# A change to a kernel

A Trainium2 kernel in Tile. Each change is traced through the code before it is run; then its result is given, and at the end why.

## The inputs

From the reference program:

~~~python
D_MODEL = 1024
BATCH = 1
SEQ = 512
DEPTH = 1
DEC_BATCH = 1
DEC_SEQ = 64
PAST_LEN = 256
CHUNK = 64
Q_BLOCK = 128
EPS = 1e-6
SSD_HEADS = 8
SSD_HEAD_DIM = 64
SSD_WIDTH = SSD_HEADS * SSD_HEAD_DIM
SSD_GROUPS = 2
D_STATE = 128
CONV_W = 4
CONV_DIM = SSD_WIDTH + 2 * SSD_GROUPS * D_STATE
MLA_HEADS = 8
QK_NOPE = 64
QK_ROPE = 32
V_HEAD = 64
Q_LORA = 256
KV_LORA = 128
MLA_WIDTH = MLA_HEADS * V_HEAD
ROPE_BASE = 10000.0
MIX_WIDTH = SSD_WIDTH + MLA_WIDTH
S_Z = SSD_WIDTH
S_XBC = S_Z + CONV_DIM
S_DT = S_XBC + SSD_HEADS
S_Q = S_DT + Q_LORA
IN_PROJ = S_Q + KV_LORA + QK_ROPE
D_FF = -(-(8 * D_MODEL) // (3 * 256)) * 256
kernel_name = "hybrid_ssd_mla_streaming_step"
~~~

The reference program's inputs, by name, type and shape:

~~~text
x_prompt: float32 [1, 512, 1024]
x_sample: float32 [1, 64, 1024]
cache_mla_ckv: float32 [1, 1, 256, 128]
cache_mla_krope: float32 [1, 1, 256, 32]
state_ssm: float32 [1, 1, 8, 64, 128]
state_conv: float32 [1, 1, 3, 1024]
w_in: float32 [1, 1024, 1960]
w_uq: float32 [1, 256, 768]
w_uk: float32 [1, 128, 8, 64]
w_uv: float32 [1, 128, 8, 64]
w_out: float32 [1, 1024, 1024]
norm_mix: float32 [1, 1024]
q_norm: float32 [1, 256]
kv_norm: float32 [1, 128]
ssd_norm: float32 [1, 512]
conv_w: float32 [1, 4, 1024]
conv_b: float32 [1, 1024]
dt_bias: float32 [1, 8]
a_log: float32 [1, 8]
d_skip: float32 [1, 8]
norm_ffn: float32 [1, 1024]
w_gate: float32 [1, 1024, 2816]
w_up: float32 [1, 1024, 2816]
w_down: float32 [1, 2816, 1024]
norm_final: float32 [1024]
~~~

## The kernel

This version passes the check below. Parts that the changes do not touch are left out, as marked.

~~~python
from contextlib import ExitStack
import numpy as np
import concourse.bacc as bacc
import concourse.bass as bass
import concourse.tile as tile
from concourse import mybir
from concourse.bass_utils import run_bass_kernel_spmd
from concourse._compat import with_exitstack
F32 = mybir.dt.float32
F32R = mybir.dt.float32r
AF = mybir.ActivationFunctionType
ALU = mybir.AluOpType
AX = mybir.AxisListType.X
PSUM = bass.MemoryType.PSUM
DRAM = bass.MemoryType.DRAM
P = 128
D = 1024
KT = D // P
TP, TS = 512, 64
T = TP + TS
TH = T // 2
PAST = 256
NKEY = T + PAST
H = 8
LQ, LKV = 256, 128
NOPE, ROPE, HD = 64, 32, 64
DFF = 2816
FT = DFF // P
FH = FT // 2
EPS = 1e-6
SCALE = (NOPE + ROPE) ** -0.5
UPW = 3 + TP + 3 + TS
LAST = 18
BLOCKS = tuple(range(0, LAST - 1, 4))
C_NM, C_NF, C_NL, C_QN, C_KN, C_SN = 0, 8, 16, 24, 26, 27
C_CW, C_CB, C_DS, C_DB, C_AL, C_N = 31, 63, 71, 75, 83, 91
WT_XBC, WT_Z = 0, 8
SM_M = 48
ORDER_CONV = "c3 c6 D c0 c2 U K R c4 c1 c5 c7 Q"
ORDER_SSD = "z0 a4 e4 b4 a0 z2 z1 s4 e0 a1 e1 z3 b0 P g4 s0 a2 g0 b1 s1 v0 v1 e2 a3 e3 g1 p0 b2 q00 k00 k01 q01 p1 k11 s2 b3 s3 g3 g2 k10 q10"
ORDER_ATT = "q11 N S03 y0 y1 y2 S01 S02 S00 S04 S13 y3 T00 X t0 S12 S11 T02 T01 F0 S14 p2 q20 V0 k20 k21 q21 S23 S10 W0 p3 T11 S24 S22 q30 F2 T12 T10 S21 k30 q31 k31 F3 S20 t1 V1 W1 S33 S32 T20 S30 t2 T21 T22 S34 V2 W2 T32 S31 F4 F5 F7 T31 T30 t3 F6 W3 V3"
ORDER_FFN = "O0 O1 Q0 G0 O2 x0 O3 Q1 Q3 O5 x1 Q2 O4 Q4 O6 x2 O7 Q5 x3 Q7 Q6"
@with_exitstack
def hybrid_layer_kernel(ctx: ExitStack, tc: tile.TileContext, a, o):
    nc = tc.nc
    pe, act, dve, pool, sp = nc.tensor, nc.scalar, nc.vector, nc.gpsimd, nc.sync
    def open_pool(name, **kw):
        p = tc.tile_pool(name=name, reuse_waits="tile", **kw)
        return p, p.__enter__()
    def close(p):
        p.__exit__(None, None, None)
    cst = ctx.enter_context(tc.tile_pool(name="cst", bufs=1))
    tpool = ctx.enter_context(tc.tile_pool(name="tpool", bufs=7))
    wpool = ctx.enter_context(tc.tile_pool(name="wpool", bufs=8))
    midp = ctx.enter_context(tc.tile_pool(name="midp", bufs=1))
    cpool = ctx.enter_context(tc.tile_pool(name="cpool", bufs=5))
    a_, apool = open_pool("apool", bufs=4)
    y_, ypool = open_pool("ypool", bufs=4, side="right")
    dpool = ctx.enter_context(tc.tile_pool(name="dpool", bufs=1, space=DRAM))
    psA_, psA = open_pool("psA", bufs=2, space=PSUM)
    def slot(pl, tag, name, **kw):
        return pl.tile([P, 2, T], F32, tag=tag, name=name, **kw)
    def tmp(name, w=T):
        return tpool.tile([P, UPW], F32, tag="t", name=name)[:, :w]
    def halves(ap):
        return ap.rearrange("p (a b) -> p a b", a=2)
    par = cst.tile([P, C_N], F32, name="par")
    act.dma_start(par, a["par"])
    act.preload_act_table_set("natural_log_exp_and_others")
    ident = cst.tile([P, P], F32, name="ident")
    upper = cst.tile([P, P], F32, name="upper")
    ones = cst.tile([P, P], F32, name="ones")
    pool.memset(ones, 1.0)
    epsb = cst.tile([P, 1], F32, name="epsb")
    pool.memset(epsb, EPS)
    nepsb = cst.tile([P, 1], F32, name="nepsb")
    pool.memset(nepsb, -0.5 * EPS)
    def col(c):
        return par[:, c : c + 1]
    wout, win = [wpool], [wpool]
    def wslot(wp, name, dt=F32):
        return wp.tile([P, 1024], dt, tag="w", name=name)
    def split_weights(raw, name, wp=None):
        n = raw.shape[1]
        hi, lo = (wslot(wp or wout[0], f"{z}_{name}", F32R)[:, :n] for z in ("wh", "wl"))
        act.copy(hi, raw)
        dve.tensor_tensor(lo, raw, hi.bitcast(F32), ALU.subtract)
        return hi, lo
    def weights(src, n, name):
        raw = wslot(win[0], f"wr_{name}")
        sp.dma_start(raw[:, :n], src)
        return split_weights(raw[:, :n], name)
    def product(ps, terms, n, start=True, stop=True, m=P):
        last = len(terms) - 1
        for k, ((whi, wlo), (xhi, xlo)) in enumerate(terms):
            for i, (w, x) in enumerate(((whi, xhi), (whi, xlo), (wlo, xhi))):
                for hf in range(2):
                    pe.matmul(
                        ps[:m, hf, :n], w, x[:, hf * n : (hf + 1) * n],
                        start=start and k == 0 and i == 0, stop=stop and k == last and i == 2,
                    )
    def wk(w, k, m=P):
        return tuple(z[:, k * m : (k + 1) * m] for z in w)
    def hilo(s):
        r = s.bitcast(F32R)
        return r[:, 0], r[:, 1]
    def split_scaled(s, src, g):
        act.activation(s.bitcast(F32R)[:, 0], src, AF.Copy if g is None else AF.Identity, scale=1.0 if g is None else g)
        if g is None:
            dve.tensor_tensor(s.bitcast(F32R)[:, 1], src, s[:, 0], ALU.subtract)
        else:
            dve.scalar_tensor_tensor(s.bitcast(F32R)[:, 1], src, g, s[:, 0], ALU.mult, ALU.subtract)
    def sum_squares(ssq, src, first):
        if first:
            act.activation(ssq, src, AF.Square)
        else:
            q = tmp("sq", src.shape[1])
            act.activation(q, src, AF.Square)
            dve.tensor_tensor(ssq, ssq, q, ALU.add)
    def mm_tile(name):
        return psA.tile([P, 2, 512], F32, tag="mm", name=name)
    def channel_sums(ssq, ps):
        for hf in range(2):
            pe.matmul(ps[:, hf, :TH], ones, ssq[:, hf * TH : (hf + 1) * TH], start=True, stop=True)
        return ps
    def norm_steps(R, src, n, view=lambda z: z, eps=True):
        w = R.shape[1] if len(R.shape) == 2 else T
        y0, nv, u = (view(tmp(f"nr_{z}", w)) for z in "yvu")
        def first():
            act.activation(y0, src, AF.Ln, scale=1.0 / n, bias=epsb if eps else 0.0)
            dve.tensor_scalar(nv, src, -0.5 / n, -0.5 * EPS if eps else 0.0, ALU.mult, ALU.add)
            act.activation(y0, y0, AF.Exp, scale=-0.5)
            act.activation(u, y0, AF.Square)
        def second():
            dve.tensor_tensor(u, u, nv, ALU.mult)
            dve.scalar_tensor_tensor(R, u, 1.5, y0, ALU.add, ALU.mult)
        return first, second, nv
    def norm_half(R, src, n, view=lambda z: z):
        first, second, nv = norm_steps(R, src, n, view)
        first()
        second()
        return nv
    def norm_factor(R, ps, n):
        norm_half(halves(R), ps[:, :, :TH], n, halves)
    NF = 3
# ... lines 146 to 149 left out
    R1 = cst.tile([P, T], F32, name="R1")
    R1h = halves(R1)
    pss = [psS.tile([P, 2, 512], F32, name=f"ps_first{i}") for i in range(2)] + [mm_tile("ps_first2")]
# ... lines 153 to 155 left out
    xsd, bc, sz = (midp.tile([P, 4, T], F32, tag=z, name=z) for z in ("xsd", "bc", "sz"))
    xrs = []
    for k in range(KT):
# ... lines 159 to 161 left out
        wr = st.tile([P, NF * P], F32, tag="raw", name=f"wr_first{k}", bufs=KT)
        wh = st.tile([P, NF * P], F32R, tag="hi", name=f"wh_first{k}")
        wl = st.tile([P, NF * P], F32R, tag="lo", name=f"wl_first{k}")
# ... lines 165 to 178 left out
    ckv = ckp.tile([P, 2, NKEY], F32R, name="ckv")
    krall = ckp.tile([ROPE, NKEY], F32, name="krall")
    qk_, qkp = open_pool("qkp", bufs=1, side="right")
    qk_bufs = [
        (qkp.tile([100, 2, T], F32, name=f"qs{i}"), qkp.tile([100, 2, NKEY], F32, name=f"ks{i}")) for i in range(2)
# ... lines 184 to 210 left out
    def small_ps(tag, name):
        return psb.tile([P, 512], F32, tag=tag, name=name)
    def norm_ps():
        return psb.tile([P, 2, 512], F32, tag="nm", name="ps_norm", bufs=1)
    def steps(order, **do):
        for z in order.split():
            do[z[0]](*(int(i) for i in z[1:]))
    def in_tile(t, m=P):
        w = weights(a["w_in"][t][:, : KT * m], KT * m, f"in{t}")
        ps = mm_tile(f"ps_in{t}")
        product(ps, [(wk(w, k, m), xs[k]) for k in range(KT)], TH, m=m)
        return ps[:m, :, :TH]
    k1, k2, kr1, kr2, kt, qt0, qt1 = (
        rotp.tile([P, T], F32, name=z) for z in ("k1", "k2", "kr1", "kr2", "kt", "qt0", "qt1")
    )
    wsm = rotp.tile([P, KT, SM_M], F32, name="w_small")
# ... lines 227 to 236 left out
        cols = slice(hf * TH, (hf + 1) * TH)
# ... lines 238 to 258 left out
    NCH = 5
    NC8 = NCH * H
    g1 = lambda name, w=NC8: ckp.tile([P, w], F32, name=name)
    ch = lambda z: z.rearrange("p (c h) -> p c h", h=H)
    dt, e, s1, qq, acc = g1("dt"), g1("sp_e"), g1("sp_s"), g1("sp_q"), g1("sp_a")
    ea, dA, cum, ncum = g1("ea", H), g1("dA"), g1("cum"), g1("ncum")
    cumT = ckp.tile([NC8, P], F32, name="cumT")
    cumD = dpool.tile([NC8, P], F32, name="cumD")
    def step_sizes():
        pdt = small_ps("sc", "ps_dt")
        for c in range(NCH):
            n = P if c < 4 else TS
            pe.transpose(pdt[:n, c * 24 : c * 24 + 24], k1[0:24, c * P : c * P + n], ident[:24, :24])
        pool.memset(dt, 0.0)
        dv = pdt[:, : 24 * NCH].rearrange("p (c h) -> p c h", h=24)[:, :, 16:24]
        dve.tensor_copy(ch(dt)[:, :4], dv[:, :4])
# ... lines 275 to 278 left out
        act.preload_act_table_set("exp_and_others")
        dve.tensor_scalar(s1, e, 2.0, None, ALU.add)
        dve.reciprocal(s1, s1)
        dve.tensor_tensor(s1, s1, e, ALU.mult)
        dve.tensor_tensor(qq, s1, s1, ALU.mult)
        dve.tensor_scalar(acc, qq, 1.0 / 15, None, ALU.mult)
        for d in (13, 11, 9, 7, 5, 3):
            dve.scalar_tensor_tensor(acc, acc, 1.0 / d, qq, ALU.add, ALU.mult)
        dve.scalar_tensor_tensor(acc, acc, 1.0, s1, ALU.add, ALU.mult)
        dve.tensor_scalar(dt, dt, 0.0, None, ALU.max)
        dve.scalar_tensor_tensor(dt, acc, 2.0, dt, ALU.mult, ALU.add)
        pool.memset(dt[TS:, 4 * H :], 0.0)
        act.activation(ea, par[:, C_AL : C_AL + H], AF.Exp)
        dve.scalar_tensor_tensor(ch(dA), ch(dt), -1.0, ea.unsqueeze(1).to_broadcast([P, NCH, H]), ALU.mult, ALU.mult)
    def step_sums():
        pcum = small_ps("sc", "ps_cum")
        pe.matmul(pcum[:, :NC8], upper, dA, start=True, stop=True)
        dve.tensor_copy(cum, pcum[:, :NC8])
        dve.tensor_scalar(ncum, pcum[:, :NC8], -1.0, None, ALU.mult)
    def step_rows():
        pct = small_ps("sc", "ps_cumT")
        pe.transpose(pct[:NC8, :P], cum, ident)
        dve.tensor_copy(cumT, pct[:NC8, :P])
        pool.dma_start(cumD, cumT)
    hcw = cst.tile([P, 40], F32, name="hcw")
    dve.tensor_scalar(hcw, par[:, C_CW : C_CW + 40], 0.5, None, ALU.mult)
    hist = cst.tile([P, 8, 3], F32, name="hist")
    sp.dma_start(hist, a["state_convT"])
    nconv = cst.tile([P, 8, 6], F32, name="nconv")
    def conv_tile(t):
        ps = in_tile(WT_XBC + t)
        up = tmp(f"up{t}", UPW)
        pool.memset(up[:, 0:3], 0.0)
        act.copy(up[:, 3 + TP : 6 + TP], hist[:, t])
        dve.tensor_tensor(up[:, 3 : 3 + TH], ps[:, 0], R1[:, :TH], ALU.mult)
        dve.tensor_tensor(up[:, 3 + TH : 3 + TP], ps[:, 1, : TP - TH], R1[:, TH:TP], ALU.mult)
        dve.tensor_tensor(up[:, 6 + TP :], ps[:, 1, TP - TH :], R1[:, TP:], ALU.mult)
        pool.tensor_copy(nconv[:, t, 0:3], up[:, TP : TP + 3])
        pool.tensor_copy(nconv[:, t, 3:6], up[:, UPW - 3 :])
        n = UPW - 3
        acc = tmp(f"cacc{t}", n)
# ... lines 320 to 327 left out
    def k_rope():
        kr = (kr1, kr2)
        c16, s16 = cs[0:16, 0], cs[0:16, 1]
        for i, (f, g, op) in enumerate(((c16, s16, ALU.subtract), (s16, c16, ALU.add))):
            dve.tensor_tensor(kr[i][0:16], k1[0:16], f, ALU.mult)
            dve.tensor_tensor(kt[0:16], k2[0:16], g, ALU.mult)
            dve.tensor_tensor(kr[i][0:16], kr[i][0:16], kt[0:16], op)
            pool.dma_start(krall[i * 16 : i * 16 + 16, :T], kr[i][0:16])
        pool.dma_start(krall[:, T:], a["cache_kropeT"])
        pool.dma_start(o["kropeT"], krall[:, :T])
    rrp = []
    def q_rope():
        w = weights(a["w_uqr"], 512, "uqr")
        rr = []
        for i in range(2):
            ps = mm_tile(f"ps_qr{i}")
            product(ps, [(wk(w, 2 * i + k), cqn[k]) for k in range(2)], TH)
            rr.append(ps[:, :, :TH])
        c0, c1 = halves(cs[:, 0]), halves(cs[:, 1])
        s = slot(cpool, "c", "rrp")
        for i, (f, g, u, op) in enumerate(((c0, c1, qt0, ALU.subtract), (c1, c0, qt1, ALU.add))):
            dve.tensor_tensor(halves(s[:, i]), rr[0], f, ALU.mult)
            dve.tensor_tensor(halves(u), rr[1], g, ALU.mult)
            dve.tensor_tensor(s[:, i], s[:, i], u, op)
        rrp.append(s)
    steps(ORDER_CONV, c=conv_tile, D=step_sizes, U=step_sums, K=k_rope, R=step_rows, Q=q_rope)
    close(rw_)
    close(rot_)
    win[0] = wpool
    close(psB_)
    close(psA_)
    psQ_, psq = open_pool("psQ", bufs=3, space=PSUM)
    psH_, psh = open_pool("psH", bufs=2, space=PSUM)
    def bank(tag, name):
        return (psq if tag == "sc" else psh).tile([P, 512], F32, tag=tag, name=name, bufs={"sc": 3, "pp": 3, "hm": 2}[tag])
    def product_halves(terms, n, name, evac, hfs=(0, 1)):
        for hf in hfs:
            ps = bank("hm", f"{name}_{hf}")
            cols = slice(hf * n, (hf + 1) * n)
            for k, ((whi, wlo), (xhi, xlo)) in enumerate(terms):
                for i, (w, x) in enumerate(((whi, xhi), (whi, xlo), (wlo, xhi))):
                    pe.matmul(
                        ps[:, :n], w, x[:, cols], start=k == 0 and i == 0, stop=k == len(terms) - 1 and i == 2,
                    )
            evac(ps[:, :n], cols)
    def z_tile(t):
        w = weights(a["w_in"][WT_Z + t], 1024, f"z{t}")
        zh, th = tmp(f"zh{t}"), tmp(f"zt{t}")
        def evac(ps, cols):
            dve.scalar_tensor_tensor(zh[:, cols], ps, 0.5, R1[:, cols], ALU.mult, ALU.mult)
        product_halves([(wk(w, k), xs[k]) for k in range(KT)], TH, f"ps_z{t}", evac)
        act.activation(th, zh, AF.Tanh)
        dve.scalar_tensor_tensor(sz[:, t], th, 1.0, zh, ALU.add, ALU.mult)
    ssd_, sd = open_pool("ssd", bufs=2, side="right")
    hs = sd.tile([P, 512], F32, tag="hT", name="h_s0", bufs=3)
    sp.dma_start(hs, a["state_ssmT"])
    half, pre = {}, {}
    hT = {4: hs, 0: None}
    def chunk_a(c):
        L = P if c < 4 else TS
        t0 = c * P
        tk = slice(t0, t0 + L)
        cb = sd.tile([P, H, P], F32, tag="cumb", name=f"cumb{c}")
        sp.dma_start(cb, cumD[c * H : c * H + H].unsqueeze(0).to_broadcast([P, H, P]))
        el = sd.tile([P, H], F32, tag="el", name=f"el{c}")
        act.activation(el, cb[:, :, L - 1], AF.Exp)
        ecp = sd.tile([P, 4, P], F32, tag="ecp", name=f"ecp{c}")
        for j in range(2):
            src = cumD[c * H : c * H + H].rearrange("(a b) l -> a b l", b=2)[:, j]
            sp.dma_start(ecp[64 * j : 64 * j + 64], src.unsqueeze(0).to_broadcast([64, 4, P]))
        px = bank("sc", f"ps_x{c}")
        for t in range(4):
            pe.transpose(px[:L, t * P : t * P + P], xsd[:, t, tk], ident)
        xdt = sd.tile([P, 512], F32, tag="xdt", name=f"xdt{c}")
# ... lines 402 to 409 left out
        bt = sd.tile([P, 256], F32, tag="bt", name=f"bt{c}")
        act.copy(bt[:L], pb[:L, :256])
        half[c] = L, tk, cb, ecp, el, xdt, pb, bt
    def chunk_e(c):
        L, tk, cb, ecp, el, xdt, pb, bt = half.pop(c)
        pool.affine_select(
            out=cb[:L, :, :L], in_=cb[:L, :, :L], pattern=[[0, H], [1, L]], compare_op=ALU.is_ge, fill=-1e30,
            base=0, channel_multiplier=-1,
        )
        E = sd.tile([P, H, P], F32, tag="E", name=f"E{c}")
# ... lines 420 to 422 left out
        xw = sd.tile([P, 512], F32, tag="xw", name=f"xw{c}")
# ... lines 424 to 433 left out
    def chunk_b(c):
        L, tk, ecp, el, xdt, bt, xw, wts = pre[c]
        yv = xsd[:, :, tk]
        py = bank("pp", f"ps_y{c}")
# ... lines 438 to 444 left out
        for t in range(4):
            dve.scalar_tensor_tensor(
                xsd[:, t, tk], xsd[:, t, tk], col(C_DS + t), py[:, t * P : t * P + L], ALU.mult, ALU.add,
            )
        if hT[c] is not None:
            pi = bank("pp", f"ps_i{c}")
            for p in range(4):
# ... lines 452 to 454 left out
    def chunk_s(c):
# ... lines 456 to 460 left out
        hn = sd.tile([P, 512], F32, tag="hT", name=f"h_{c}", bufs=3)
        if h is None:
            act.copy(hn, pst)
        else:
            hv = lambda z: z.rearrange("p (h q) -> p h q", h=H)
            dve.tensor_tensor(hv(hn), hv(h), el.unsqueeze(2).to_broadcast([P, H, HD]), ALU.mult)
            dve.tensor_tensor(hn, hn, pst, ALU.add)
# ... lines 468 to 473 left out
    def gate(c):
        L = P if c < 4 else TS
        tk = slice(c * P, c * P + L)
        yv = xsd[:, :, tk]
        dve.tensor_tensor(yv, yv, sz[:, :, tk], ALU.mult)
        q = tmp(f"ysq{c}", 4 * L).rearrange("p (t l) -> p t l", t=4)
        act.activation(q, yv, AF.Square)
        ps = bank("pp", f"ps_g{c}")[:, :L]
        for t in range(4):
            pe.matmul(ps, ones, q[:, t], start=t == 0, stop=t == 3)
        act.copy(ssy[:, tk], ps)
    KTILES = [(i * P, P) for i in range(4)] + [(TP, TS), (T, P), (T + P, P)]
# ... lines 486 to 500 left out
    def pair_proj(p):
# ... lines 502 to 507 left out
        if p < 2:
            sp.dma_start(ks[64:96], krall.unsqueeze(1).to_broadcast([ROPE, 2, NKEY]))
        def evac_q(ps, cols):
            for j in range(2):
                (dve.tensor_copy if j else act.copy)(qs[0:64, j, cols], ps[64 * j : 64 * j + 64])
        def evac_k(ps, cols):
            for j in range(2):
                act.copy(ks[0:64, j, cols], ps[64 * j : 64 * j + 64])
# ... lines 516 to 520 left out
    def table():
        act.preload_act_table_set("natural_log_exp_and_others")
    pairs = dict(p=pair_proj, q=lambda p, hf: qk_steps[p][0](hf), k=lambda p, hf: qk_steps[p][1](hf))
    steps(ORDER_SSD, z=z_tile, a=chunk_a, e=chunk_e, b=chunk_b, s=chunk_s, g=gate, v=v_tiles, P=table, **pairs)
    sp.dma_start(o["convT"], nconv)
    close(ssd_)
    att_, ap_ = open_pool("att", bufs=1, side="right")
    prs, pts = {}, {}
    def soft(p, i, scs, nk):
        n = len(scs)
        mx = ap_.tile([P, 2], F32, tag="mx", name="mx", bufs=4)
        sm = ap_.tile([P, 2], F32, tag="sm", name="sm", bufs=4)
        pr = ap_.tile([P, n, nk], F32, tag=f"pr{i}", name=f"pr_{p}_{i}", bufs=2)
# ... lines 534 to 537 left out
        for j in range(n):
            if j:
                act.activation(pr[:, j], pr[:, j], AF.Identity, scale=sm[:, j : j + 1])
            else:
                dve.tensor_scalar(pr[:, j], pr[:, j], sm[:, j : j + 1], None, ALU.mult)
        prs[p, i] = pr
    def scores(p, i):
# ... lines 545 to 559 left out
    SBLOCKS = ((0, 0, TS), (1, TS, P), (2, TS + P, P))
    def turn(p, b0):
        bs = ((0,), (1,), (2, 3))[b0]
        w = sum(4 - b for b in bs) * P
        pt = ap_.tile([P, 2, w], F32, tag=f"pt{bs[0]}", name=f"pt{p}_{bs[0]}")
        for j in range(2):
            pp, k = bank("pp", f"ptp{p}_{bs[0]}_{j}"), 0
            for b in bs:
                pts[p, b, j] = pt[:, j, k : k + (4 - b) * P]
                for i in range(b, 4):
                    pe.transpose(pp[:, k : k + P], prs[p, i][:, j, b * P : b * P + P], ident)
                    k += P
            (dve.tensor_copy if j else act.copy)(pt[:, j], pp[:, :w])
    def turn_s(p):
        pt = ap_.tile([P, 3 * P], F32, tag="pts", name=f"pts{p}")
        pp = bank("pp", f"ptp{p}_s")
        for b, k0, kn in SBLOCKS:
            pe.transpose(pp[:kn, b * P : b * P + P], prs[p, 4][:, 0, k0 : k0 + kn], ident)
        act.copy(pt[:TS, :P], pp[:TS, :P])
        dve.tensor_copy(pt[:, P : 3 * P], pp[:, P : 3 * P])
        pts[p, 4] = pt
    def cat(p, pv, q):
        if p not in ocs:
            ocs[p] = slot(cpool, "c", f"cat_o{p}")
        o = ocs[p]
        act.copy(o.bitcast(F32R)[:, 0, q], pv)
        dve.tensor_tensor(o.bitcast(F32R)[:, 1, q], pv, o[:, 0, q], ALU.subtract)
    def values(p):
        pv = bank("pp", f"pv{p}")
        for b in range(4):
            for j in range(2):
                h = 2 * p + j
                pe.matmul(
                    pv[64 * j : 64 * j + 64, b * P :], V[b][:, h * HD : (h + 1) * HD], pts[p, b, j],
                    start=b == 0, stop=True, skip_group_check=b > 0,
                )
        cat(p, pv, slice(0, TP))
    def values_s(p):
        pv = bank("pp", f"pvs{p}")[:, :TS]
        for b, k0, kn in SBLOCKS:
            for j in range(2):
                h = 2 * p + j
                pe.matmul(
                    pv[64 * j : 64 * j + 64], V[4 + b][:kn, h * HD : (h + 1) * HD],
                    pts[p, 4][:kn, b * P + j * TS : b * P + j * TS + TS], start=b == 0, stop=b == 2,
                )
        cat(p, pv, slice(TP, T))
    w_o, begun = {}, set()
    def out_tile(hfs, t):
        terms = []
        for hf in hfs:
            if (hf, t // 2) not in w_o:
                w_o[hf, t // 2] = weights(a["w_out"][hf, t // 2], 1024, f"out{hf}_{t}")
            w = tuple(z[:, t % 2 * 512 : t % 2 * 512 + 512] for z in w_o[hf, t // 2])
            x = cat_y if hf == 0 else [hilo(ocs[k]) for k in range(4)]
            terms += [(wk(w, k), x[k]) for k in range(4)]
        begun.add(t)
        def evac(ps, cols):
            dve.tensor_tensor(x2[t][:, cols], ps, x2[t][:, cols], ALU.add)
        product_halves(terms, TH, f"ps_o{hfs[-1]}_{t}", evac)
    cat_y, x2, x2t = [], [], []
    Ry = tmp("Ry")
    def norm_y():
        for hf in range(2):
            cols = slice(hf * TH, (hf + 1) * TH)
            norm_half(Ry[:, cols], ssy[:, cols], 512)
    def cat_tile(t):
        dve.scalar_tensor_tensor(xsd[:, t], xsd[:, t], col(C_SN + t), Ry, ALU.mult, ALU.mult)
        s = slot(ypool, "a1", f"cat_y{t}")
        split_scaled(s, xsd[:, t], None)
        cat_y.append(hilo(s))
    def load_x2():
        for i2, tag in enumerate(("bc", "sz")):
            z = midp.tile([P, 4, T], F32, tag=tag, name=f"x2_{i2}")
            sp.dma_start(z, a["xT"][:, 4 * i2 : 4 * i2 + 4])
            x2t.append(z)
            x2.extend(z[:, j] for j in range(4))
    ocs = {}
    steps(
        ORDER_ATT, g=gate, N=norm_y, y=cat_tile, X=load_x2, S=scores, T=turn, t=turn_s, V=values, W=values_s,
        F=lambda t: out_tile((0,), t), **pairs,
# ... lines 641 to 645 left out
    w2pool = ctx.enter_context(tc.tile_pool(name="w2pool", bufs=10, reuse_waits="tile"))
    xop = ctx.enter_context(tc.tile_pool(name="xop", bufs=1, reuse_waits="tile"))
    fz = midp.tile([P, 4, T], F32, tag="xsd", name="fz")
# ... lines 649 to 652 left out
    def x_operands(kp):
        last = len(xops) == 3
        if last:
            close(y_)
            pl = ctx.enter_context(tc.tile_pool(name="xop_last", bufs=1, reuse_waits="tile"))
        z = (pl if last else xop).tile([P, 2, 7, TH], F32, name=f"xop{kp}")
        zr = z.bitcast(F32R)
        e, d, t13, t24 = (tmp(f"xv{kp}_{i}").rearrange("p (a b) -> p a b", a=2) for i in range(4))
        for i, v in enumerate((e, d)):
            act.activation(v, halves(x2[2 * kp + i]), AF.Identity, scale=col(C_NF + 2 * kp + i))
        dve.tensor_tensor(t13[:, 0], e[:, 1], e[:, 0], ALU.subtract)
        dve.tensor_tensor(t13[:, 1], e[:, 1], d[:, 1], ALU.subtract)
        dve.tensor_tensor(t24[:, 0], d[:, 1], t13[:, 0], ALU.subtract)
        dve.tensor_tensor(t24[:, 1], d[:, 0], t24[:, 0], ALU.subtract)
        for v, r in ((e[:, :1], XB11), (d, XB21), (t13, XT1), (t24, XT2)):
            r = slice(r, r + v.shape[1])
            act.copy(zr[:, 0, r], v)
            dve.tensor_tensor(zr[:, 1, r], v, z[:, 0, r], ALU.subtract)
        xops[kp] = zr
    def gu_weights(f):
        return block_weights(*(a["w_gu"][f, :, i] for i in range(2)), f"gu{f}", lambda z: z.rearrange("p (e b m) -> e p b m", e=2, m=P))
    def down_weights(f, h):
        ts, n = (slice(4 * h, 4 * h + 4), 4) if h is not None else (slice(0, KT), 2)
        src = a["w_down"][ts, :, f * P : (f + n) * P].rearrange("(t i) k c -> i k t c", i=2)
        return block_weights(src[0], src[1], f"db{f}_{h}", lambda z: z.rearrange("p (b e m) -> e p b m", e=2, m=P))
    def halves_of(z):
        return z.rearrange("p (e b m) -> e p b m", e=2, m=P)
    def block_weights(src1, src2, name, blocks):
        n = len(gu_dma)
        sums = dve
        r2, r1, s1, s2 = (wslot((w2pool, wpool)[n > 0], f"{name}_{z}") for z in range(4))
        shaped = lambda z: z if len(src1.shape) == 2 else z.rearrange("p (t c) -> p t c", t=src1.shape[1])
        sp.dma_start(shaped(r2), src2)
        gu_dma.append(sp.dma_start(shaped(r1), src1).ins)
        l, r = ((lambda z, i=i: (blocks if z is r1 or z is r2 else halves_of)(z)[i]) for i in range(2))
        sums.tensor_tensor(l(s1), l(r2), r(r2), ALU.add)
        sums.tensor_tensor(l(s2), l(r2), l(r1), ALU.subtract)
        sums.tensor_tensor(r(s1), l(s1), l(r1), ALU.subtract)
        sums.tensor_tensor(r(s2), r(r1), r(s1), ALU.subtract)
        a22 = wslot(w2pool, f"{name}_a22", F32R)
        act.copy(l(a22), r(r2))
        out = {"A22": (l(a22), r(a22))}
        for names, w in (("A11", "A12"), r1), (("S1", "S2"), s1), (("S3", "S4"), s2):
            hi, lo = split_weights(w, f"{name}_{names[0]}", wp=w2pool)
            for i, z in enumerate(names):
                out[z] = tuple((blocks if w is r1 else halves_of)(y)[i] for y in (hi, lo))
        dve.tensor_tensor(r(a22), r(r2), l(a22).bitcast(F32), ALU.subtract)
        return out
    w_gu, squared, gu_dma = {}, [], []
    held, blocks, fz2, wpair = {}, [], [], [None]
    def square(t):
        sum_squares(ss2, x2[t], not squared)
        squared.append(t)
    def prefetch(f):
        w_gu[f] = gu_weights(f)
    def last_out(t):
        hfs = (1,) if t in begun else (0, 1)
        if t == 6:
            with tc.issue_after(gu_dma[0]):
                out_tile(hfs, t)
        else:
            out_tile(hfs, t)
    steps(ORDER_FFN, G=prefetch, O=last_out, Q=square, x=x_operands)
    KPS = tuple(int(z[1]) for z in ORDER_FFN.split() if z[0] == "x")
    PRODUCTS = (("A11", XB11), ("A12", XB21), ("S4", XB22), ("A22", XT4), ("S1", XT1), ("S2", XT2), ("S3", XT3))
    def block_product(ps, w, i, kps=KPS, first=True, last=True, onto=False):
        n, xi = PRODUCTS[i - 1]
        for kp in kps:
            (whi, wlo), x = (z[:, kp] for z in w[n]), xops[kp][:, :, xi]
            for j, (p, q) in enumerate(((whi, x[:, 0]), (whi, x[:, 1]), (wlo, x[:, 0]))):
                pe.matmul(
                    ps, p, q, start=not onto and first and kp == kps[0] and j == 0,
                    stop=onto or (last and kp == kps[-1] and j == 2), skip_group_check=onto,
                )
    def fbank(tag, name):
        return bank(tag, name)[:, :TH]
    prod = {}
    ss3 = ctx.enter_context(tc.tile_pool(name="ss3pool", bufs=1, reuse_waits="tile")).tile([P, T], F32, name="ss3")
    HC = [slice(hf * TH, (hf + 1) * TH) for hf in range(2)]
    def combine(i, ps, g, u):
        gl, gr, ul, ur = g[:, :TH], g[:, TH:], u[:, :TH], u[:, TH:]
        if i == 1:
            act.copy(gl, ps)
            return
        for out, other in {6: ((ul, gl),), 2: ((gl, gl),), 5: ((ur, ul),), 3: ((gr, ur),), 7: ((ur, ur), (ul, ul)), 4: ((ul, ul),)}[i]:
            dve.tensor_tensor(out, other, ps, ALU.add)
    ORDER = (1, 6, 2, 5, 3, 7, 4)
    def gu_first():
# ... lines 741 to 746 left out
        for ps, i in zip(b, ORDER):
            block_product(ps, w, i, KPS[3:], False)
            combine(i, ps, g, u)
        for hf in range(2):
            ps = fbank("hm", "ps_n2")
            pe.matmul(ps, ones, ss2[:, hf * TH : (hf + 1) * TH], start=True, stop=True)
            cols = HC[hf]
            nv = norm_half(R2[:, cols], ps, D)
            act.mul(ss3[:, cols], nv, -2.0 * D * EPS / P)
        act.preload_act_table_set("silu_and_others")
        dve.tensor_tensor(g, g, R2, ALU.mult)
        finish(f, g, u)
    def finish(f, g, u):
        act.activation(g, g, AF.Silu)
        dve.tensor_tensor(u, u, g, ALU.mult)
        if f < LAST:
            return paired(f, u)
        s = slot(cpool, "c", f"pr{f}")
        split_scaled(s, u, None)
        prod[f] = hilo(s)
    def gu_steps(f):
        w = w_gu.pop(f) if f in w_gu else gu_weights(f)
        g, u = tmp(f"g{f}"), tmp(f"u{f}")
        gl, gr, ul, ur = g[:, :TH], g[:, TH:], u[:, :TH], u[:, TH:]
        x, y, z = fbank("sc", f"ps_x{f}"), fbank("pp", f"ps_y{f}"), fbank("pp", f"ps_z{f}")
        def m1():
            block_product(x, w, 1)
            act.copy(y, x)
        def m6():
            block_product(x, w, 6, onto=True)
            act.copy(ul, x)
        def m7():
            block_product(z, w, 7)
            act.copy(ur, z)
        def m2():
            block_product(y, w, 2, onto=True)
            dve.tensor_tensor(gl, y, R2[:, :TH], ALU.mult)
        def m5():
            block_product(x, w, 5, onto=True)
            dve.tensor_tensor(ur, x, ur, ALU.add)
        def m4():
            block_product(z, w, 4, onto=True)
            dve.tensor_tensor(ul, z, ul, ALU.add)
        def m3():
            block_product(x, w, 3, onto=True)
            dve.tensor_tensor(gr, x, R2[:, TH:], ALU.mult)
            finish(f, g, u)
        return m1, (m4, m3), (m6, m7, m2, m5)
    wout[0] = w2pool
    def paired(f, u):
        held[f] = u
        k = (f - BLOCKS[0]) % 4
        if k == 3 or f == 1:
            pair(f)
# ... lines 801 to 822 left out
    def down_steps(fs, w, t, b, by_dma=True):
# ... lines 824 to 826 left out
        B, C = (tmp(f"d{i}{fs[0]}_{t}") for i in "bc") if by_dma else (None, None)
        def sums(ps, i, onto=False):
            name, xi = PRODUCTS[i - 1]
            for k, q in enumerate(qs):
                whi, wlo = (z[:, b + k] for z in w[name])
                o = q[xi]
                for j, (l, r) in enumerate(((whi, o[:, 0]), (whi, o[:, 1]), (wlo, o[:, 0]))):
                    pe.matmul(
                        ps, l, r, start=not onto and k == 0 and j == 0, stop=onto or (k == n - 1 and j == 2), skip_group_check=onto,
                    )
        def out(v, cols, ps):
            if by_dma:
                act.copy(v[:, cols], ps)
            else:
                y = x2[t + 1][:, cols]
                dve.tensor_tensor(y, ps, y, ALU.add)
        def add_to(t, v):
            if by_dma:
                pool.dma_start(x2[t], v, accum_op=ALU.add)
        def m1():
            sums(x, 1)
            act.copy(y, x)
        def m6():
            sums(x, 6, True)
            out(B, HC[0], x)
        def m7():
            sums(z, 7)
            out(C, HC[1], z)
        def m2():
            sums(y, 2, True)
            dve.tensor_tensor(x2[t][:, :TH], y, x2[t][:, :TH], ALU.add)
        def m5():
            sums(x, 5, True)
            out(B, HC[1], x)
            add_to(t + 1, B)
        def m4():
            sums(z, 4, True)
            out(C, HC[0], z)
            add_to(t + 1, C)
        def m3():
            sums(x, 3, True)
            dve.tensor_tensor(x2[t][:, TH:], x, x2[t][:, TH:], ALU.add)
        return m1, (m4, m3), (m6, m7, m2, m5)
    def down_blocks(fs, h, late):
# ... lines 871 to 887 left out
        return late
    def down_half(ps, terms, cols, first=True, last=True):
        for k, ((whi, wlo), (xhi, xlo)) in enumerate(terms):
            for i, (w, x) in enumerate(((whi, xhi), (whi, xlo), (wlo, xhi))):
                pe.matmul(
                    ps, w, x[:, cols], start=first and k == 0 and i == 0, stop=last and k == len(terms) - 1 and i == 2,
                )
    CUTS = (*BLOCKS, LAST, FT)
    PARTS = tuple(range(i, j) for i, j in zip(CUTS, CUTS[1:]))
    gu_first()
    fz2.append(midp.tile([P, 4, T], F32, tag="xsd", name="fz2"))
# ... lines 899 to 914 left out
    NL = len(prev)
    wd = [weights(a["w_dlast"][i], 1024, f"dl{i}") for i in range(NL)]
    def last_terms(t):
        return [(wk(wd[(t * NL + k) // KT], (t * NL + k) % KT), prod[f]) for k, f in enumerate(prev)]
# ... lines 919 to 921 left out
    def lbank(tag, name, i):
        return bank(tag, name)[:, : parts[i].stop - parts[i].start]
    def add(t, i, ps):
        y = x2[t][:, parts[i]]
        dve.tensor_tensor(y, ps, y, ALU.add)
    def gain(t, i):
        y = x2[t][:, parts[i]]
        act.activation(y, y, AF.Identity, scale=col(C_NL + t))
    def outs(i, t, r, rp):
        y = x2[t][:, parts[i]]
        if t == KT - 1:
            dve.scalar_tensor_tensor(y, y, col(C_NL + t), r, ALU.mult, ALU.mult)
        elif t in POOLS[i]:
            pool.tensor_tensor(y, y, rp, ALU.mult)
        else:
            dve.tensor_tensor(y, y, r, ALU.mult)
    SENDS = ((2, sp), (3, act), (4, sp), (5, act), (0, sp), (6, act), (7, sp), (1, act))
    def send(i, t, n, q):
        q.dma_start(o["yT"][:, t : t + n, parts[i]], x2t[t // 4][:, t % 4 : t % 4 + n, parts[i]])
    POOLS = ((0, 1), (0, 1))
    ORDERS = ((0, 4, 1, 5, 2, 3, 6, 7), (0, 2, 3, 1, 4, 5, 6, 7))
    OUTS = {3: (0, 1), 4: (2, 3, 4), 5: (5, 6), 6: (7,)}
    ps = [lbank(tag, f"ps_l0_{t}", 0) for t, tag in enumerate(("hm", "hm", "sc", "pp"))]
    for t in range(4):
        down_half(ps[t], last_terms(t)[:-1], parts[0], True, False)
    for t in range(KT):
# ... lines 948 to 958 left out
        if t in (0, 2, 4):
            pool.tensor_tensor(ss3[:, parts[0]], ss3[:, parts[0]], z, ALU.add)
        elif t == KT - 1:
            for z in (sql[:, parts[0]], z):
# ... lines 963 to 967 left out
    NP = 4
    def packed(ps, x, start, stop):
        for hf in range(2):
            pe.matmul(ps[64 * hf : 64 * hf + 64, :W2], ones[:, :64], x[:, hf * W2 : (hf + 1) * W2], start=start, stop=stop)
    def done(i, r, rp):
        for k, t in enumerate(ORDERS[i]):
            yield lambda: outs(i, t, r, rp)
    with tc.manual_schedule(engines={pe.engine, dve.engine, pool.engine, act.engine}):
        pn0, pn1 = lbank("sc", "ps_n3_0", 0), bank("pp", "ps_n3_1")
        first, second, _ = norm_steps(pn0, pn0, D, eps=False)
        q = []
        sent = [set(), set()]
        def out(i, k, r, rp):
            t = ORDERS[i][k]
            outs(i, t, r, rp)
            sent[i].add(t)
            if i == 0 and t ^ 1 in sent[i]:
                send(i, t & 6, 2, sp)
        for t in range(KT):
            p = lbank(("hm", "sc", "pp")[t % 3], f"ps_l1_{t}", 1)
# ... lines 988 to 992 left out
            if t == 2:
                second()
                act.copy(R3[:, parts[0]], pn0)
            q.append(tmp("sq", W1))
            act.activation(q[t], x2[t][:, parts[1]], AF.Square)
            if t < KT - 1:
                gain(t, 1)
            for k in {0: (), 1: (1, 0)}.get(t, (t,) if t < NP else ()):
                pool.tensor_tensor(ss3[:, parts[1]], ss3[:, parts[1]], q[k], ALU.add)
            for k in OUTS.get(t, ()):
                out(0, k, pn0, R3[:, parts[0]])
# ... lines 1004 to 1007 left out
        first, second, _ = norm_steps(Rp, pn1[:, :W2], D, eps=False)
# ... lines 1009 to 1011 left out
        for _ in range(7):
            pe.matmul(warm[:, :P], ones, ones, start=True, stop=True)
        pr1 = [lbank("sc", f"ps_r3_{z}", 1) for z in range(2)]
        for z in pr1:
            for hf in range(2):
                row = ident[:, 64 * hf : 64 * hf + 1].to_broadcast([P, P])
                pe.matmul(z[:, hf * W2 : (hf + 1) * W2], row, Rp, start=True, stop=True)
        act.copy(R3[:, parts[1]], pr1[1])
        for k in range(KT):
            out(1, k, pr1[0], R3[:, parts[1]])
# ... lines 1022 to 1026 left out
def _places(text):
    for z in text.split():
        a, _, b = z.partition("-")
        yield from range(int(a), int(b or a) + 1)
def issue_in_order(tc, nc):
    engines = {"PE": nc.tensor, "DVE": nc.vector, "ACT": nc.scalar, "POOL": nc.gpsimd, "SP": nc.sync}
    info = mybir.DependencyInfo(mybir.DependencyClass.NoSync, mybir.DependencyReason.DATA)
    for name, text in ISSUE.items():
        made = [i for i in nc.cur_bb.bb.instructions if i.engine == engines[name].engine]
        order = list(_places(text))
        for a, b in zip(order, order[1:]):
            tc.add_manual_dep(made[b], made[a].name, info, reason="issue order")
ISSUE = {
    "PE": """
0-7 20 14-15 8-10 21-25 11 16-19 32-43 56 12-13 26-31 44-45 57-61 74-75 50-55 68-73 76-79 92 46-49 62-64 86-91 104-105
65-67 80-85 98-102 93-97 110-115 128-129 106-109 122-125 134-135 103 116-120 130-133 148-151 121 136-141 126-127
142-147 152-171 174 270-271 175-177 272-274 178-187 172-173 188-269 275-370 373-420 371 421-468 372 469-601 613-636
602-612 637 641-644 638-640 657-659 665-688 660 689-736 661-662 737-760 771-794 663-664 645-652 763-766 653-656
795-818 767-770 761-762 819-826 859-861 833-836 862-864 827-832 865-866 837-839 867 880-883 840 868-870 841 845-852
871-873 853-856 874-879 842-843 904-906 857-858 884-887 907-909 844 888 910-912 892-903 889-891 913-915 925-934
916-921 935 939-940 922-924 936-938 949-957 964-965 941 966 945-948 967-969 942-944 970-971 958-963 972-974 976-979
975 987-988 980 984-985 1003 991-993 981-983 986 1015 1004-1006 989 994-995 1016-1021 996 1007-1014 1022-1026
1029-1034 997 1043-1045 990 1000-1002 998-999 1046-1054 1035-1042 1027-1028 1059-1060 1055 1075-1092 1056-1058
1093-1104 1121-1123 1065-1067 1124 1061-1062 1071-1072 1063-1064 1130-1132 1068-1070 1125-1129 1073 1133-1156
1105-1108 1074 1229-1237 1119-1120 1238 1241 1239-1240 1242-1252 1157 1111-1114 1109-1110 1253-1264 1158 1176
1265-1276 1115-1118 1159-1161 1177-1179 1162-1175 1277-1285 1289-1290 1180-1183 1188-1189 1184-1187 1205-1206
1190-1192 1227 1193-1198 1291-1297 1199-1201 1228 1202-1204 1286-1288 1207-1223 1318-1319 1224-1226 1298-1317
1330-1333 1342-1343 1348-1355 1344-1347 1320-1329 1334-1341 1356-1558 1560-1571 1559
""",
    "DVE": """
48 1 0 2-4 7 5-6 10 9 8 11 13 12 15 14 16-17 19 30 18 20 23 22 49 21 24 58 25 85 26-29 31-33 35 67 36 34 106 37 68-69
105 38 107-108 39 109-110 94 40 44 41 82 42 70 50-52 71 43 53 72 54 73 55 74 59-61 56 75 62-63 76 64 86 77 112 87 78
88 121 65-66 79-80 89 57 90 81 91 95 83 96-97 84 130 98-100 113 93 114-115 139 45 103 116-117 148 92 104 118 102 122
111 47 123-124 119-120 125-127 131-133 46 134 155 135 101 136 129 140-141 138 142 149 152 143 150 144 153 151 154 145
128 170 147 157 159 156 178 174 171-172 146 160-162 175 137 187 173 169 176 180 158 188 163 206 183 164-166 215 167
181 177 189 182 168 190 195 184 179 191-194 224 196-197 185-186 204 207-208 198-199 210 200-203 209 214 205 288
211-212 216-217 225 220 218-219 213 222 226 221 227 233 228 223 234 229-232 235-236 245-246 237 255 294 247 256 248
259 239 260 257-258 263 240 264 261 241-242 262 267 238 243 265 244 266 270 268 249 251 271 269 250 253 274 252 254
275 277 289 278 290 276 279 295 282 287 286 297 280 272 307 283 291 317 273 284 292 281 298 318 299 285 316 319 293
302-303 300 296 309 306 326 362 304 327 312-313 308 328 363 323 310 305 301 311 314 322 329 367 324 330 364 320 315
365 336 325 337 321 331 333 366 341 340 338 332 334 346 345 342 335 339 344 349 352 358 343 350 377 359 347 351 368
353 360 354 361 356 355 348 357 369-373 376 374 390 375 382 378 383-384 389 379 385-387 380 397 405 381 388 391 394
393 398 395 392 399 401 420 396 402-403 400 406 404 408 407 412 409-410 417 414 418 416 413 421 411 423 422 419
424-425 428 426-427 415 431 429 432-433 430 434 438 436 435 437 442 439 443 441 440
""",
    "ACT": """
0-5 8 6-7 11 10 9 13 12 16 14-15 19 17-18 21 20 24 23 40 22 44 25-26 52 27-31 56 32-36 50 48 41 49 60 42-43 45-46 51
47 64 53 37 68 54-55 57-58 72 59 61 38-39 62 76 63 65-66 77 67 69-71 92 73-75 79 78 90 81-82 94 87 80 83 86 104 84
88-89 85 100 93 96 116 102 101 97 99 103 98 126 105 108 95 107 91 113-114 110 156 122 115 163 117 109 111 106 112 119
139 127 135 134 140 128 141 138 137 136 124 120-121 123 129 143 130 210 131 151 132-133 149 147 150 145 148 154 152
146 125 144 158-159 142 157 153 155 118 160 212 161-162 164-165 170 172 171 166 168 180-181 169 186 174 187 175 189
176 167 190 177 192 173 178-179 193 188 195 194 182 196 183 200 191 184 197 208 185 199 227 201-202 213 215-216 203
217-218 209 205 219 234 198 206 204 211 220 214 207 233 221 240-241 223 228 243-244 242 226 271 222 224 229 235 231
230 225 272 237-239 236 245 251 246 252 248 278 247 255 254 249-250 232 257-259 256 261 253 262-264 268-270 260
265-267 273-276 284 277 280-282 285 293 287 283 279 286 288 291 289 302 290 292 294-296 298 300 297 301 303-304 299
305-307 309-310 308 312 311 316-317 313 315 314
""",
    "POOL": """
0-3 7 18 28 4 8 5 9 6 10 26-27 11 29 12-17 20-22 19 23-25 31 30 32-42 53 55 57 59 54 56 58 60 43-52 61-68
""",
    "SP": """
11-14 16 15 18 17 19-20 22 21 25 24 39 23 37 26 40 33 38 41-43 34 44 32 45 81 46-48 57 64 79 59 58 56 62 61 65 63 60
83 70 74 67 69 68 71 78 80 88 73 75 72 66 89 77 76 82 86 90-92 87 93 100 103 101-102 104-105
""",
}
def _tables():
    inv = (1.0 / (10000.0 ** (np.arange(0, ROPE, 2, dtype=np.float32) / np.float32(ROPE)))).astype(np.float32)
    pos = np.concatenate([np.arange(TP), PAST + np.arange(TS)]).astype(np.float32)
    ang = (pos[None, :] * inv[:, None]).astype(np.float32)
    cs = np.stack([np.cos(ang), np.sin(ang)], axis=1).astype(np.float32)
    return np.tile(cs, (H, 1, 1))
def _layout(v):
    c = np.ascontiguousarray
    f = lambda n: np.asarray(v[n])
    ins = {}
    x = np.concatenate([f("x_prompt")[0], f("x_sample")[0]], axis=0)
    ins["xT"] = c(x.T.reshape(KT, P, T).transpose(1, 0, 2))
    w = f("w_in")[0]
    z0, x0, d0, q0, k0 = 0, 512, 1536, 1544, 1800
    def tile_k(cols):
        m = cols.shape[1]
        r = np.zeros((P, KT * P), cols.dtype)
        r[:, : KT * m] = cols.reshape(KT, P, m).transpose(1, 0, 2).reshape(P, KT * m)
        return r
    sm = np.zeros((D, SM_M), w.dtype)
# ... lines 1112 to 1126 left out
    r1 = wq[..., NOPE : NOPE + 16].reshape(2, P, P)
    r2 = wq[..., NOPE + 16 :].reshape(2, P, P)
    ins["w_uqr"] = c(np.concatenate([r1[0], r1[1], r2[0], r2[1]], axis=1))
    ins["w_uv"] = c(f("w_uv")[0].reshape(LKV, H * HD))
    ins["w_out"] = c(f("w_out")[0].reshape(2, 4, P, 4, 2, P).transpose(0, 3, 2, 4, 1, 5).reshape(2, 4, P, 1024))
    g = f("w_gate")[0].reshape(KT, P, FT, P).transpose(2, 1, 0, 3)
    u = f("w_up")[0].reshape(KT, P, FT, P).transpose(2, 1, 0, 3)
    eo = lambda z: np.concatenate([z[:, :, 0::2].reshape(FT, P, 512), z[:, :, 1::2].reshape(FT, P, 512)], axis=2)
    ins["w_gu"] = c(np.stack([eo(g), eo(u)], axis=2))
    dl = f("w_down")[0].reshape(FT, P, KT, P)[LAST:]
# ... lines 1137 to 1141 left out
    ins["state_convT"] = c(f("state_conv")[0, 0].T.reshape(8, P, 3).transpose(1, 0, 2))
    chan = lambda z: z.reshape(-1, P).T
    ins["par"] = c(np.concatenate([
        chan(f("norm_mix")[0]), chan(f("norm_ffn")[0]), chan(f("norm_final")), chan(f("q_norm")[0]),
# ... lines 1146 to 1148 left out
        np.tile(f("dt_bias")[0], (P, 1)), np.tile(f("a_log")[0], (P, 1)),
# ... lines 1150 to 1154 left out
_OUTS = {
    "yT": (P, KT, T), "ckvT": (LKV, T), "kropeT": (ROPE, T), "ssm_pT": (P, 512), "ssm_sT": (P, 512), "convT": (P, 8, 6),
}
def kernel(**inputs):
    ins = _layout(inputs)
    nc = bacc.Bacc("TRN2", target_bir_lowering=False, num_devices=1)
    a = {n: nc.dram_tensor(f"in_{n}", z.shape, mybir.dt.from_np(z.dtype), kind="ExternalInput").ap() for n, z in ins.items()}
    o = {n: nc.dram_tensor(f"out_{n}", s, F32, kind="ExternalOutput").ap() for n, s in _OUTS.items()}
# ... lines 1163 to 1167 left out
    conv = g["convT"].transpose(2, 1, 0).reshape(6, 8 * P)
    ssm = lambda z: z.T.reshape(1, 1, H, HD, P)
    return tuple(np.ascontiguousarray(z) for z in (
        y[None, :TP], y[None, TP:],
        g["ckvT"].T[None, None, :TP], g["kropeT"].T[None, None, :TP], ssm(g["ssm_pT"]), conv[None, None, :3],
        g["ckvT"].T[None, None, TP:], g["kropeT"].T[None, None, TP:], ssm(g["ssm_sT"]), conv[None, None, 3:],
    ))
~~~

## The check

Each version is built for the chip and then run in the instruction-level simulator with its race detector on. The run must end, and the outputs must be finite and agree with the reference within bounds. A version can fail by a data race, a semaphore race, a deadlock, NaN or inf, wrong values, a read of memory that it has not written, or a refusal by the build. The simulator fills memory that was never written with NaN and refuses most reads of bytes that still belong to an earlier tile. Tile gives a tile its slot at its first write; tiles of one tag take their slots in the order in which the code first writes them, while other ready work may be reordered; a deadlock over slots is found when the kernel is built.

## Change 1, to the kernel above

~~~diff
--- before.py
+++ after.py
@@ -32,6 +32,8 @@
 UPW = 3 + TP + 3 + TS
 LAST = 18
 BLOCKS = tuple(range(0, LAST - 1, 4))
+SUMS_BY_DMA = ('gu0', 'gu1', 'gu2', 'gu3', 'gu4')
+SEEDED = (4, 5, 6, 7)
 C_NM, C_NF, C_NL, C_QN, C_KN, C_SN = 0, 8, 16, 24, 26, 27
 C_CW, C_CB, C_DS, C_DB, C_AL, C_N = 31, 63, 71, 75, 83, 91
 WT_XBC, WT_Z = 0, 8
@@ -360,14 +362,18 @@
     psH_, psh = open_pool("psH", bufs=2, space=PSUM)
     def bank(tag, name):
         return (psq if tag == "sc" else psh).tile([P, 512], F32, tag=tag, name=name, bufs={"sc": 3, "pp": 3, "hm": 2}[tag])
-    def product_halves(terms, n, name, evac, hfs=(0, 1)):
+    def product_halves(terms, n, name, evac, hfs=(0, 1), base=None):
         for hf in hfs:
             ps = bank("hm", f"{name}_{hf}")
             cols = slice(hf * n, (hf + 1) * n)
+            onto = base is not None
+            if onto:
+                act.copy(ps[:, :n], base[:, cols])
             for k, ((whi, wlo), (xhi, xlo)) in enumerate(terms):
                 for i, (w, x) in enumerate(((whi, xhi), (whi, xlo), (wlo, xhi))):
                     pe.matmul(
-                        ps[:, :n], w, x[:, cols], start=k == 0 and i == 0, stop=k == len(terms) - 1 and i == 2,
+                        ps[:, :n], w, x[:, cols], start=not onto and k == 0 and i == 0,
+                        stop=onto or (k == len(terms) - 1 and i == 2), skip_group_check=onto,
                     )
             evac(ps[:, :n], cols)
     def z_tile(t):
@@ -616,7 +622,10 @@
         begun.add(t)
         def evac(ps, cols):
             dve.tensor_tensor(x2[t][:, cols], ps, x2[t][:, cols], ALU.add)
-        product_halves(terms, TH, f"ps_o{hfs[-1]}_{t}", evac)
+        if 1 in hfs and t in SEEDED:
+            product_halves(terms, TH, f"ps_o{hfs[-1]}_{t}", lambda ps, cols: act.copy(x2[t][:, cols], ps), base=x2[t])
+        else:
+            product_halves(terms, TH, f"ps_o{hfs[-1]}_{t}", evac)
     cat_y, x2, x2t = [], [], []
     Ry = tmp("Ry")
     def norm_y():
@@ -685,7 +694,11 @@
         sp.dma_start(shaped(r2), src2)
         gu_dma.append(sp.dma_start(shaped(r1), src1).ins)
         l, r = ((lambda z, i=i: (blocks if z is r1 or z is r2 else halves_of)(z)[i]) for i in range(2))
-        sums.tensor_tensor(l(s1), l(r2), r(r2), ALU.add)
+        if name in SUMS_BY_DMA:
+            sp.dma_start(s1[:, :512], src2[:, :512])
+            pool.dma_start(s1[:, :512], src2[:, 512:], accum_op=ALU.add)
+        else:
+            sums.tensor_tensor(l(s1), l(r2), r(r2), ALU.add)
         sums.tensor_tensor(l(s2), l(r2), l(r1), ALU.subtract)
         sums.tensor_tensor(r(s1), l(s1), l(r1), ALU.subtract)
         sums.tensor_tensor(r(s2), r(r1), r(s1), ALU.subtract)
~~~

### Trace

1. The diff, hunk by hunk.
 - Constants `SUMS_BY_DMA` (gu0 to gu4) and `SEEDED` (4 to 7) are added.
 - `product_halves` gains `base`. With it, `act.copy(ps[:, :n], base[:, cols])` seeds an "hm" bank and all matmuls run with `start=False`.
 - `out_tile`, for t in 4 to 7 with hf 1, passes `base=x2[t]` and evacuates by `act.copy`. Two DVE adds per tile go, and four ACT copies come.
 - `block_weights`, for gu0 to gu4, fills `s1[:, :512]` by one SP DMA and one accumulating Pool DMA. One DVE add goes.
 - `ISSUE` and `issue_in_order` are not touched.

2. Is the seeded bank sound? `ps` is "hm", 2 slots, columns 0:288. The Trainium skill's PSUM page says that an ACT write leaves `has_written` alone, and that a matmul without `first_mm` adds where the bit is set. Before O5, the banks of this tag served, among others, `ps_z`, `ps_o0_*` and O0 to O3, these at n = TH = 288 with `start=True` first. Those leave the bits of columns 0:288 set on all four quadrants. A seeded group never clears them, so O5, O4, O6 and O7 add onto the seed. The values are x2 + product, as before. ACT writes fp32 to PSUM, which is legal. This closes.

3. Does the DMA sum give the same bytes? `src2` is `a["w_gu"][f, :, 1]`, shape [128, 1024]. `blocks` for gu splits "(e b m)" with e = 2, so l(r2) is columns 0:512 and r(r2) is 512:1024. `halves_of` places l(s1) at 0:512. The two DMAs form the same sum. The accumulate is issued from Pool, which the skill's DMA page requires, and both DMAs write one tile, which Tile orders. This closes too.

4. What depends on the number of instructions? `made = [i for i in nc.cur_bb.bb.instructions if i.engine == ...]` and `tc.add_manual_dep(made[b], made[a].name, ...)`: each number is a position among the engine's instructions in code order. The call itself is in a part left out. PE is the first gauge of the range. ORDER_FFN makes O0, O2 to O7 with 24 matmuls each and O1 with 48, since tile 1 is not in ORDER_ATT's F steps. That is 168 + 48 = 216. The last PE number is 1571, and 1571 - 216 + 1 = 1356, which is where the PE text has `1356-1558`. So the tables end with ORDER_FFN.

5. DVE numbers of ORDER_FFN in the passing code. Counts: 16 evacuations, 4 `w_out` splits, 7 square adds (the first has none), 8 for G0, 4 × 8 for x: 67. The last is 443, so the first is 377.
 - O0: split 377, evac 378, 379. O1: evac 380, 381. Q0: none.
 - G0: l(s1) 382, l(s2) 383, r(s1) 384, r(s2) 385, splits 386 to 388, a22 residual 389.
 - O2: split 390, evac 391, 392. x0: t13 393, 394; t24 395, 396; splits 397 to 400.
 - O3: 401, 402. Q1 403, Q3 404. O5: 405 to 407. x1: 408 to 415. Q2 416. O4: 417, 418. Q4 419. O6: 420 to 422. x2: 423 to 430. O7: 431, 432. Q5 433. x3: 434 to 441. Q7, Q6: 442, 443.
 The total lands on 443. A check against the text `380 397 405 381 388 391 394 393 398 395 392 399`: 397 is the split of e alone and may come early; 405 is a weight split and needs nothing of x2; 393 precedes 395. The numbering agrees with the dependencies.

6. DVE numbers after the change. Up to 381 nothing moves, because O0 and O1 are not in `SEEDED` and no earlier step runs changed code with effect: F calls have hfs (0,). G0 loses its first add:
 - G0: l(s2) 382, r(s1) 383, r(s2) 384, splits 385 to 387, residual 388.
 - O2: split 389, evac 390, 391. x0: t13[:, 0] 392, t13[:, 1] 393, t24[:, 0] 394, t24[:, 1] 395, splits 396 to 399.
 - O3: 400, 401. Q1 402, Q3 403. O5: only the split, 404. x1: t13[:, 0] is 405.
 By 434 ORDER_FFN is over, so 435 to 443 name later DVE work.

7. Does the unchanged text still permit the dependencies? The text puts 394 before 393, 398, 395 and then 392. New 394 is `dve.tensor_tensor(t24[:, 0], d[:, 1], t13[:, 0], ALU.subtract)` and reads what new 392 writes, `t13[:, 0]`. The data edge is 392 → 394. The manual chain is 394 → 393 → 398 → 395 → 392. That is a cycle.

8. Is it the only one? The text has 405 before 381, 388, 391. New 405 is `t13[:, 0]` of x1, from e, which ACT makes from `halves(x2[2])`, both halves. New 391 is the evacuation of O2's second half into x2[2]. So 391 → ACT → 405 by data and 405 → 391 by the chain: a second cycle, independent of the first.

9. Could the base 377 be off? The PE count closes at 1356 and the DVE count at 443 separately, and the early placing of 397 and 405 fits only this numbering. A shift by one starting in G0 is certain in any case, as the branch on "gu0" removes one DVE instruction.

10. The other engines. ACT gains copies from O5 on: 16 in all, moving every later ACT number. Pool and SP each gain a DMA at gu0. These add further mismatches; PE counts do not change. An index error is not expected, since the DVE list keeps growing through the FFN if the call lies after it, and the printed lines directly after `steps(ORDER_FFN...)` hold no call.

11. Weighing. The seed and the DMA sum are both right arithmetically. The positional issue order is stale, and its edges contradict data edges on DVE on every schedule. The scheduler can never make new 394 or 392 ready, so the forecast is a deadlock found while building, ahead of any simulation.

Verdict before the run: it deadlocks (chance of passing: 4 in 100).

### Result

The version deadlocked.

~~~text
DeadlockException: Deadlock detected!
  line 1176, in kernel: with tile.TileContext(nc, schedule_with_timeline_sim=True) as tc:
~~~

## Trying a fix

Steps 6 to 8 found it: the stale DVE numbers 394 before 392, and 405 before 391, oppose data edges, hence "Deadlock detected!"; line 1176 is only the TileContext. Step 10's ACT and SP shifts need the same cure: rewritten ISSUE positions. Pool's numbers end before the addition.

~~~diff
--- before.py
+++ after.py
@@ -1079,7 +1079,7 @@
 302-303 300 296 309 306 326 362 304 327 312-313 308 328 363 323 310 305 301 311 314 322 329 367 324 330 364 320 315
 365 336 325 337 321 331 333 366 341 340 338 332 334 346 345 342 335 339 344 349 352 358 343 350 377 359 347 351 368
-353 360 354 361 356 355 348 357 369-373 376 374 390 375 382 378 383-384 389 379 385-387 380 397 405 381 388 391 394
-393 398 395 392 399 401 420 396 402-403 400 406 404 408 407 412 409-410 417 414 418 416 413 421 411 423 422 419
-424-425 428 426-427 415 431 429 432-433 430 434 438 436 435 437 442 439 443 441 440
+353 360 354 361 356 355 348 357 369-373 376 374 389 375 378 382-383 388 379 384-386 380 396 404 381 387 390 393
+392 397 394 391 398 400 415 395 401-402 399 403 405 409 406-407 411 413 410 408 416 414
+417-418 421 419-420 412 422 424 423 425 429 427 426 428 433 430 434 432 431
 """,
     "ACT": """
@@ -1092,6 +1092,6 @@
 217-218 209 205 219 234 198 206 204 211 220 214 207 233 221 240-241 223 228 243-244 242 226 271 222 224 229 235 231
 230 225 272 237-239 236 245 251 246 252 248 278 247 255 254 249-250 232 257-259 256 261 253 262-264 268-270 260
-265-267 273-276 284 277 280-282 285 293 287 283 279 286 288 291 289 302 290 292 294-296 298 300 297 301 303-304 299
-305-307 309-310 308 312 311 316-317 313 315 314
+265-267 273-276 284 277 280-282 285 293 287 283 279 286 288 291 289 310 290 292 298-300 302 304 301 309 315-316 303
+317-319 325-326 320 328 327 332-333 329 331 330
 """,
     "POOL": """
@@ -1100,5 +1100,5 @@
     "SP": """
 11-14 16 15 18 17 19-20 22 21 25 24 39 23 37 26 40 33 38 41-43 34 44 32 45 81 46-48 57 64 79 59 58 56 62 61 65 63 60
-83 70 74 67 69 68 71 78 80 88 73 75 72 66 89 77 76 82 86 90-92 87 93 100 103 101-102 104-105
+83 70 74 67 69 68 71 78 80 88 73 75 72 66 89 77 76 82 86 90-92 87 93 100 104 101-103 105-106
 """,
 }
~~~

Every surviving DVE, ACT and SP instruction regains its old relative order, with DVE ending at 434 and ACT at 333. The sixteen new ACT copies stay unlisted, so only data and slot order bind them, including around PE's late 1559. The main risks are a wrong count, since the call is not printed, and a fault of the seeded banks or the accumulating DMA that the deadlock hid. The counts close on 443, 317 and 105, which favours passing. Chance of passing: 80 in 100.

The patched version passed the check.

The pass confirms that realigned positions remove the deadlock; the patched version was not run on a chip. The patch cures the fault and gives up no part of the change. The ACT and SP hunks were not tested alone. Listing SP 103 adds one order that the data do not need: the later O5 and O6 weight loads queue behind the first DMA into s1. That Pool's numbers end before the added DMA is inferred from the printed steps, since not every Pool instruction before ORDER_FFN is printed.

## Why change 1 failed

The chains over issue positions, taken together with the data and slot dependencies, must form no cycle. The rule comes from `issue_in_order`, which takes `made[b]` by position and chains neighbours of the `ISSUE` text. Before the change the numbers matched the instructions they were written for, so these lines were safe. Seeding and the DMA sum keep the values, yet move positions on DVE, ACT and SP, so text and code have to change together.

On a chip. The build stops while the instructions are being ordered, so no program exists and nothing reaches a chip.

The trace in hindsight. One remark in step 10 is false: the Pool DMA at gu0 adds no mismatch. The printed steps of ORDER_FFN had no Pool instruction before the change, so, if the Pool text ends no later than ORDER_FFN, the new DMA comes after position 68, the last in that text; the patched version leaves the Pool list whole.

Steps 4 to 8 hold and decided the verdict. Recounted, ORDER_FFN has 67 DVE instructions, 377 to 443, before the change, and 58 after it, ending at 434.

The trace left out inversions earlier in the text, among them these two. New 390, the first evacuation of O2, stands before 378, the first of O0, although the "hm" tag has two slots. New 397, which splits d from x2[1], stands before 381, which finishes x2[1]. The message names no pair, so which loop stopped the scheduler stays open.

The patched version keeps the seeded banks and the accumulating DMA, so the check also accepts steps 2 and 3. Where `issue_in_order` is called still rests on a left-out line.

To carry over. When a kernel fixes its issue order by instruction positions, recount the positions on each engine after any added, removed or moved instruction. Then check that the chains of all engines and the data and slot dependencies together form no cycle; two instructions need not be neighbours in the list to be in one.
